# A change to a kernel

A Trainium2 kernel in Tile. Each change is traced through the code before it is run; then its result is given, and at the end why.

## The inputs

From the reference program:

~~~python
D_MODEL = 1024
BATCH = 1
SEQ = 256
DEPTH = 2
N_A_LAYERS = DEPTH // 2
N_B_LAYERS = DEPTH - N_A_LAYERS
EPS = 1e-6
PLE_DIM = 256
D_FF = ((8 * D_MODEL // 3 + 255) // 256) * 256
A_KEY_DIM = 128
A_HEADS = D_MODEL // A_KEY_DIM
A_VAL_DIM = D_MODEL // A_HEADS
A_WIDTH = A_HEADS * A_KEY_DIM
A_CHUNK = 64
B_HEADS = 16
B_NOPE = 128
B_ROPE = 64
B_VDIM = 128
B_Q_LORA = 512
B_KV_LORA = 256
Q_BLOCK = 128
ROPE_THETA = 10000.0
HEAD_DIM = 64
MOBA_HEADS = D_MODEL // (2 * HEAD_DIM)
NSA_HEADS = D_MODEL // (2 * HEAD_DIM)
NSA_KV_GROUPS = 2
NSA_HPG = NSA_HEADS // NSA_KV_GROUPS
MOBA_BLOCK = 256
MOBA_TOPK = 3
CMP_LEN = 32
CMP_STRIDE = 16
SLC_BLOCK = 64
SLC_TOPN = 16
WINDOW = 512
Q_CHUNK = 128
RMS_EPS = 1e-6
NEG = -1e9
FORCE_BONUS = 1e4
MOBA_W = MOBA_HEADS * HEAD_DIM
NSA_W = NSA_HEADS * HEAD_DIM
KV_W = NSA_KV_GROUPS * HEAD_DIM
SPLITS = [MOBA_W] * 4 + [NSA_W] + [KV_W] * 6 + [3 * NSA_HEADS] + [NSA_W]
D_IN = sum(SPLITS)
_drawn_inputs = setup_inputs
def setup_inputs(seed=0):
    out = dict(first_inputs(seed))
    for name, value in second_inputs(seed + 1).items():
        if name != "x":
            out[name + "_2"] = value
    return out
def setup_inputs(seed=0):
    import zlib
    import numpy as np
    out = dict(_drawn_inputs(seed))
    spreads = {}
    factors = {'a_out_gain': 4.461,
     'kv_norm_in': 8.0,
     'kv_latent_norm': 8.0,
     'b_q_norm': 8.0,
     'b_ada_2': 2.849,
     'pe_k_2': 8.0}
    for name, (base, spread) in spreads.items():
        noise = np.random.default_rng([zlib.crc32(name.encode()), seed]).standard_normal(out[name].shape)
        drawn = base * np.exp(spread * noise) if base else spread * noise
        out[name] = __import__('jax').numpy.asarray(drawn.astype(out[name].dtype))
    for name, factor in factors.items():
        out[name] = (out[name] * factor).astype(out[name].dtype)
    return out
~~~

## The kernel

This version passes the check below. Parts that the changes do not touch are left out, as marked.

~~~python
import math
from contextlib import ExitStack, contextmanager
import numpy as np
import concourse.bass as bass
import concourse.tile as tile
from concourse import bass_isa
from concourse import mybir
from concourse._compat import with_exitstack
F32 = mybir.dt.float32
F32R = mybir.dt.float32r
BF = mybir.dt.bfloat16
I32 = mybir.dt.int32
AF = mybir.ActivationFunctionType
OP = mybir.AluOpType
AX = mybir.AxisListType
D = 1024
FF = 2816
EPS = 1e-6
BIG = 2.0 ** 100
NEGM = -1e30
# ... lines 21 to 26 stand in the diff
    1008981770, 1005959600, 1001931932, 998911607, 995049016, 991652109, 988353832, 984533390,
    981668463, 977573004, 974350870, 970790693, 967166816, 964208661, 960132947, 957076594]
C_DIST, C_DISTC, C_OKC, C_INVF, C_SGN, C_ID, C_MASK, C_COLS = (
    0, 384, 414, 416, 417, 418, 546, 1314)
def constants():
# ... lines 32 to 35 left out
    for i, m in enumerate((1, 2, 4, 8, 16)):
# ... lines 37 to 45 left out
    for a in range(2):
# ... lines 47 to 49 left out
        c[:, C_OKC + a] = tt >= 31
# ... lines 51 to 57 left out
class Builder:
    def __init__(self, ctx, tc, a, stop=None):
        self.tc, self.nc, self.a, self.stop = tc, tc.nc, a, stop
        pool = lambda n, b, **k: ctx.enter_context(tc.tile_pool(name=n, bufs=b, **k))
# ... lines 62 to 66 left out
        self.t2p = pool("t2", 5)
        self.h32p = pool("h32", 2)
        self.junkp = pool("junk", 1)
        self.t1p = pool("t1", 3)
        self.pp = pool("P", 4)
        self.ptp = pool("PT", 2)
        self.biasp = pool("bias", 2)
# ... lines 74 to 92 stand in the diff
        return self.t4(dt, name).rearrange("p (k n) -> p k n", k=k)
    def t4hl(self, name):
        return [self.t4v(4, F32R, name) for _ in range(2)]
    def t2(self, dt=F32, name="t2"):
        return self.t2p.tile([128, 512], dt, name=name, tag="t2")
    def t1(self, dt=F32, name="t1"):
        return self.t1p.tile([128, 256], dt, name=name, tag="t1")
    def prob(self):
# ... lines 101 to 114 stand in the diff
        for view, ap in parts:
            nc.sync.dma_start(out=view(raw), in_=ap)
        if self.then:
# ... lines 118 to 121 left out
        for k in range(0, nk, per):
# ... lines 123 to 125 left out
            for src, dst in order or [(lambda r: r,) * 2]:
                x = src(raw[:, k:k + m])
                nc.scalar.copy(out=dst(hl[0]), in_=x)
# ... lines 129 to 131 left out
    def kunit(self, w, k0, nk, c0, n, **how):
        ap = w[k0 * 128:(k0 + nk) * 128, c0:c0 + n].rearrange("(k p) n -> p k n", p=128)
        return self.unit([(lambda r: r, ap)], nk, n, **how)
    @staticmethod
# ... lines 136 to 144 stand in the diff
    @contextmanager
    def group(self, on=True):
        self.ngrp += 1
        keep, self.grp = self.grp, self.ngrp if on else self.grp
        yield
# ... lines 150 to 159 stand in the diff
        for _, fn in due:
            fn()
    def weave(self, main, extra):
        keep, self.steps = self.steps, []
# ... lines 164 to 167 left out
        self.steps = keep
        k = 0
        for i, m in enumerate(ms):
            self.steps.append(m)
            while k < len(es) and (k + 1) * n <= (i + 1) * len(es) + n // 2:
                self.steps.append(es[k])
                k += 1
    def flush(self):
        st, W, wait = self.steps, {}, []
        n = len(st)
        def load(j):
            if j < n:
                W[j] = st[j].load() if st[j].load else None
        begun = set()
        def begin(j, t):
            if st[j].first and (j, t) not in begun:
                begun.add((j, t))
                st[j].first(t)
        def second():
            j = wait.pop(0)
            w = W.pop(j)
            if st[j].tok:
                begin(j, 1)
                st[j].tok(1, w)
                self.event()
            if st[j].joint:
                st[j].joint(w)
                self.event()
        for j in range(AHEAD):
            load(j)
        for i in range(n):
            g = st[i].grp
            if st[i].tok:
                begin(i, 0)
                st[i].tok(0, W[i])
                self.event()
            load(i + AHEAD)
            wait.append(i)
            last = g is not None and (i + 1 == n or st[i + 1].grp != g)
            while wait and (last or len(wait) > LAG) and (last or g is None or st[wait[0]].grp != g):
                if last and len(wait) == 1 and i + 1 < n:
                    begin(i + 1, 0)
                second()
        while wait:
# ... lines 212 to 217 stand in the diff
        self.idt = const.tile([128, 128], F32, name="idt")
        nc.scalar.dma_start(out=self.idt, in_=a["consts"][:, C_ID:C_ID + 128])
        self.X = [const.tile([128, D], F32, name=f"X{t}") for t in range(2)]
# ... lines 221 to 231 left out
    def setup_rest(self):
        nc, a = self.nc, self.a
        self.C = self.const.tile([128, C_ID], F32, name="C")
        nc.scalar.dma_start(out=self.C, in_=a["consts"][:, :C_ID])
# ... lines 236 to 240 left out
    def columns(self, name, rows):
        nc = self.nc
        R, o = self.t1(name="rows")[:, :128], 0
        for n, pat in rows:
            ap = self.a[n].rearrange(pat, **({"r": 2} if "r" in pat else {"p": 128}))
            nc.scalar.dma_start(out=R[o:o + ap.shape[0]], in_=ap)
            self.go[n] = name, o
            o += ap.shape[0]
        ps = self.tr()[:, :o]
# ... lines 250 to 255 left out
    def stat(self, t, g, ss):
        junk = self.junkp.tile([128, 512], BF, name="junk", tag="junk")
        self.nc.scalar.activation(out=junk, in_=self.X[t][:, g * 512:(g + 1) * 512], func=AF.Square, scale=D ** -0.5,
                                  accum_out=ss[:, g:g + 1])
    def after(self, t, g, nxt):
# ... lines 261 to 276 left out
        ss = self.ss[t]
# ... lines 278 to 287 left out
        self.src[t] = X
# ... lines 289 to 295 left out
    def rsqrt(self, ss, w=1):
# ... lines 297 to 304 left out
    def rstd(self, src, n):
        junk, ss = self.junkp.tile([128, 512], BF, name="junk", tag="junk"), self.small(1, "ss")
        self.nc.scalar.activation(out=junk[:, :n], in_=src, func=AF.Square, scale=n ** -0.5, accum_out=ss)
        return self.rsqrt(ss)
    def put_T(self, t, src, nk, outs, shift=None):
# ... lines 310 to 328 left out
        self.nc.scalar.copy(out=dst[0], in_=src)
        self.nc.vector.tensor_tensor(out=dst[1], in0=src, in1=dst[0], op=OP.subtract)
    def norm(self, t, gains, shift=None, more=()):
        with self.tc.high_priority(offset=HPT):
            self.put_T(t, self.src[t], 8, list(more) + [(gains, self.hT_dst)], shift)
        return self.r[t]
    def tsl(self, v, k, t):
        return [x[:, k, t * 128:(t + 1) * 128] for x in v]
    def ffn(self, l, j, nxt, r=None):
# ... lines 338 to 340 left out
        S = {} if r is None else r
        def aT(k, t):
            return self.tsl(S["aT", k // 4], k % 4, t)
        def first(t):
            S["r", t] = self.norm(t, gains)
        def put(t, c, u, m):
            ps = self.tr().rearrange("p (k n) -> p k n", k=4)
            for k in range(m):
                nc.tensor.transpose(ps[:, k], u[:, k * 128:(k + 1) * 128], self.idt)
# ... lines 350 to 352 left out
        for c in range(6):
            n = 512 if c < 5 else 256
            nk = 1024 // n
            for k0 in range(0, 8, nk):
                def load(c=c, k0=k0, n=n, nk=nk):
                    parts = []
                    for g in range(2):
                        ap = w1[k0 * 128:(k0 + nk) * 128, g * FF + c * 512:g * FF + c * 512 + n]
                        parts.append((lambda r, g=g: r.rearrange("p k (g n) -> p k g n", g=2)[:, :, g],
                                      ap.rearrange("(k p) n -> p k n", p=128)))
# ... lines 363 to 369 stand in the diff
                        for g, ps in enumerate(banks):
                            self.mm3(ps, self.tsl(self.hT, k0 + k, t), self.cols(w[k], slice(g * 512, (g + 1) * 512)),
                                     k0 + k == 0, k0 + k == 7)
                    if k0 + nk == 8:
                        s, u = self.t2(name="sil"), self.t2(name="au")
                        with self.tc.high_priority(offset=60):
                            nc.scalar.activation(out=s[:, :n], in_=gu[0], func=AF.Silu, scale=S["r", t])
# ... lines 377 to 381 left out
        self.out_proj(22, lambda kp: self.kunit(w2, kp * 2, 2, 0, D), aT, self.residual(0.5, nxt))
    def residual(self, f, nxt="plain"):
        def fin(t, ps):
            X = self.X[t]
            for g in range(2):
                s = slice(g * 512, (g + 1) * 512)
                if f == 1.0:
                    self.nc.vector.tensor_tensor(out=X[:, s], in0=ps[g], in1=X[:, s], op=OP.add)
                else:
                    self.nc.vector.scalar_tensor_tensor(out=X[:, s], in0=ps[g], scalar=f, in1=X[:, s],
                                                        op0=OP.mult, op1=OP.add)
                self.after(t, g, nxt)
        return fin
    def out_proj(self, nk, load, aT, fin, last=2):
        S = {}
# ... lines 397 to 403 stand in the diff
                                 kp == 0 and k == 0, end and k == 1)
                if end:
                    with self.tc.high_priority(offset=60):
                        fin(t, S[t])
            if kp == nk // 2 - last:
                self.ngrp += 1
            keep, self.grp = self.grp, self.ngrp if kp >= nk // 2 - last else self.grp
            self.add(lambda kp=kp: load(kp), tok)
            self.grp = keep
    def act_gemm(self, w, c0, n, fin, first=None, K=8, h=None, **how):
        S = {}
        h = h or (lambda k, t: self.tsl(self.hT, k, t))
        per = min(K, 2048 // n)
        k0 = 0
        while k0 < K:
            nk = min(per, K - k0)
            def tok(t, wt, k0=k0, nk=nk):
                if k0 == 0:
                    S[t] = self.acc()
# ... lines 423 to 425 left out
                if k0 + nk == K:
                    with self.tc.high_priority(offset=60):
                        fin(t, S[t])
            self.add(lambda k0=k0, nk=nk: self.kunit(w, k0, nk, c0, n, **how), tok,
                     first=first if k0 == 0 else None)
            k0 += nk
    def ple(self, l, nxt):
        nc, a = self.nc, self.a
        S = {}
        gains = self.gcol("norm_gains", l * 32 + 24, 8)
        def load_in():
            S["p"] = self.t4(name="pt")[:, :512].rearrange("p (t n) -> p t n", t=2)
            nc.scalar.dma_start(out=S["p"], in_=a["p"][l, 0].rearrange("(t p) n -> p t n", p=128))
            S["pT"] = self.t4v(4, F32R, "pT")
            return self.kunit(a["ple_w_in"][l], 0, 2, 0, D)
        def first_in(t):
            if t:
                return
            for t in range(2):
                ps = self.tr().rearrange("p (k n) -> p k n", k=4)
                for k in range(2):
                    nc.tensor.transpose(ps[:, k], S["p"][:, t, k * 128:(k + 1) * 128], self.idt)
                S["pT", t] = [S["pT"][:, 2 * i:2 * i + 2, t * 128:(t + 1) * 128] for i in range(2)]
# ... lines 449 to 455 stand in the diff
                    self.mm3(ps[g], [x[:, k] for x in S["pT", t]], self.cols(w[k], s), k == 0, k == 1)
                nc.scalar.copy(out=S["in", t][:, s], in_=ps[g])
        def fin(g):
            def f(t, ps):
                s = slice(g * 512, (g + 1) * 512)
                sg, y = self.t2(name="sg"), self.t2(name="y")
                nc.scalar.activation(out=sg, in_=ps, func=AF.Sigmoid, scale=S["r", t])
                nc.vector.tensor_tensor(out=y, in0=S["in", t][:, s], in1=sg, op=OP.mult)
                nc.vector.tensor_tensor(out=self.X[t][:, s], in0=self.X[t][:, s], in1=y, op=OP.add)
                self.after(t, g, nxt)
# ... lines 466 to 468 left out
        self.add(load_in, tok_in, first=first_in)
        with self.group():
            self.act_gemm(a["ple_w_gate"][l], 0, 512, fin(0), first=first)
            self.act_gemm(a["ple_w_gate"][l], 512, 512, fin(1), spare=True)
    def lower_bounds(self):
# ... lines 474 to 476 left out
        mx = self.small(8, "mx")
        e = self.small(16, "e01")
        nc.vector.tensor_tensor(out=mx, in0=l0, in1=l1, op=OP.max)
        nc.vector.tensor_tensor(out=e[:, :8], in0=l0, in1=mx, op=OP.subtract)
        nc.vector.tensor_tensor(out=e[:, 8:], in0=l1, in1=mx, op=OP.subtract)
        nc.scalar.activation(out=e, in_=e, func=AF.Exp)
        nc.vector.tensor_tensor(out=lb[:, 16:24], in0=e[:, :8], in1=e[:, 8:], op=OP.add)
        nc.vector.reciprocal(out=lb[:, 16:24], in_=lb[:, 16:24])
        nc.vector.tensor_tensor(out=lb[:, 0:8], in0=e[:, :8], in1=lb[:, 16:24], op=OP.mult)
        nc.vector.tensor_scalar(out=lb[:, 8:16], in0=lb[:, 0:8], scalar1=-1.0, scalar2=1.0, op0=OP.mult, op1=OP.add)
    def hgrn(self):
        nc, a = self.nc, self.a
        w = a["a_w_in"][0]
        S = {"v": {}, "sg": {}, "fqk": {}, "og": {}}
# ... lines 491 to 496 left out
            def f(t, ps):
                if t == 0:
                    S["v", hg] = self.t4v(2, name="v")
                nc.scalar.copy(out=S["v", hg][:, t], in_=ps)
            return f
        def fin_g(hg):
            def f(t, ps):
                if t == 0:
                    S["sg", hg] = self.t4v(2, name="sg")
                nc.scalar.activation(out=S["sg", hg][:, t], in_=ps, func=AF.Sigmoid)
# ... lines 507 to 533 left out
        def chain(hg):
# ... lines 535 to 548 left out
            def keep(t, ps, lev, wide=False):
                for b, r in enumerate(halves):
                    c = slice(0, 128) if wide and b == 0 else r
                    n = c.stop - c.start
                    nc.vector.copy_predicated(out=accs[t].rearrange("p (h n) -> p h n", h=4)[r, :, c],
                                              mask=S["masks"][r, lev, c][:, None, :].to_broadcast([64, 4, n]),
# ... lines 555 to 596 left out
        def outs(hg):
            accs, sx = S["st", hg]
            S["og"][hg] = self.t4hl("og")
            for t in range(2):
# ... lines 601 to 606 left out
                sq, ss, o = self.t2(name="sq"), self.small(4, "ss4"), self.t2(name="o")
# ... lines 608 to 614 left out
        def put(hg, t, ov):
            pt = self.tr().rearrange("p (k n) -> p k n", k=4)
# ... lines 617 to 649 left out
        for name, turn in (("cosT", 0.25), ("sinT", 0.0)):
# ... lines 651 to 674 left out
    def shared_kv(self):
        nc, a, const = self.nc, self.a, self.const
        S = {}
# ... lines 678 to 686 left out
        def fin(t, ps):
# ... lines 688 to 694 left out
        def put(t, c):
            self.put_T(t, c, 2, [(self.gcol("kv_latent_norm", 0, 2), lambda g: self.ckvT)])
            if t == 1:
                pt = self.tr()[:, :256]
                for u in range(2):
                    nc.tensor.transpose(pt[:, u * 128:(u + 1) * 128], S["c", u][:, 256:384], self.idt)
                self.rope(pt, 1.0, self.krT)
        with self.group():
            self.act_gemm(a["kv_w_down"], 0, 320, fin, first=first, h=lambda k, t: self.tsl(kvT[k // 4 * 4], k % 4, t))
        return S
    def exps(self, ps, bias, P, rs, more=0):
        nc = self.nc
        mx = self.small(2, "mx")
        for t, s in enumerate((slice(0, 128), slice(128, 384))):
            o = s.start + (t + 1) * more
            nc.vector.tensor_tensor_reduce(out=P[:, s], in0=ps[:, o:o + s.stop - s.start], in1=bias[:, s], scale=-1.0,
                                           scalar=3e38, op0=OP.add, op1=OP.min, accum_out=mx[:, t:t + 1])
            nc.scalar.activation(out=P[:, s], in_=P[:, s], func=AF.Exp, scale=-1.0, bias=mx[:, t:t + 1],
                                 accum_out=rs[:, t:t + 1])
    def scaled(self, P, r):
        for t, s in enumerate((slice(0, 128), slice(128, 384))):
            self.nc.vector.tensor_scalar(out=P[:, s], in0=P[:, s], scalar1=r[:, t:t + 1], scalar2=None, op0=OP.mult)
    def softmax(self, ps, bias):
        P, rs, ri = self.prob()[:, :384], self.small(2, "rs"), self.small(2, "ri")
        self.exps(ps, bias, P, rs)
        self.nc.vector.reciprocal(out=ri, in_=rs)
        self.scaled(P, ri)
# ... lines 722 to 727 stand in the diff
        PT = self.ptp.tile([128, 384], F32, name="PT", tag="PT")
        nc.scalar.copy(out=PT, in_=pt)
        return PT
    def mla(self):
        nc, a = self.nc, self.a
        S = {}
        gains = self.gcol("norm_gains", 32 + 8, 8)
        cqT = [x[:, 0:4] for x in self.hT]
        def make_mask(_):
            cmask = S["mask"] = self.t4(name="cmask")[:, :384]
            nc.vector.tensor_scalar(out=cmask, in0=self.C[:, C_DIST:C_DIST + 384], scalar1=1e6, scalar2=NEGM,
# ... lines 739 to 741 left out
        def fin_dq(t, ps):
            c = self.t2(name="cq")
            nc.scalar.activation(out=c, in_=ps, func=AF.Copy, scale=S["r", t])
# ... lines 745 to 747 left out
        scale = 192.0 ** -0.5
        def kv_up(g):
            def tok(t, w):
                if t == 0:
                    S["V", g] = self.t4(name="V").rearrange("p (t n) -> p t n", t=2)
                ps = self.acc()
                for k in range(2):
                    self.mm3(ps.rearrange("p (h n) -> p h n", h=4), self.tsl(self.ckvT, k, t),
                             [x.rearrange("p (h c n) -> p h c n", h=4, c=2)[:, :, 1] for x in w[k]], k == 0, k == 1)
                nc.vector.tensor_copy(out=S["V", g][:, t], in_=ps)
            def joint(w):
                KT = S["K", g] = self.t4(name="KT").rearrange("p (h n) -> p h n", h=4)
                for h2 in range(2):
                    ps = self.acc()
                    for i in range(2):
                        for k in range(2):
                            c = (2 * h2 + i) * 256
                            self.mm3(ps[:, i * 256:(i + 1) * 256], self.cols(w[k], slice(c, c + 128)),
                                     [x[:, k] for x in self.ckvT], k == 0, k == 1)
                    nc.vector.tensor_copy(out=KT[:, 2 * h2:2 * h2 + 2], in_=ps.rearrange("p (h n) -> p h n", h=2))
            return tok, joint
        def load_q(c0):
            src = lambda r: r.rearrange("p k (h n) -> p k h n", h=2)
            order = [(lambda r: src(r)[:, :, :, 0:128], lambda r: src(r[:, :, 0:256])),
                     (lambda r: src(r)[:, :, :, 128:192], lambda r: src(r[:, :, 256:384]))]
            ap = a["b_w_uq"][0][:, c0:c0 + 384].rearrange("(k p) n -> p k n", p=128)
            return self.unit([(lambda r: r, ap)], 4, 384, order)
        def q_up(g, h2):
            def joint(w):
                qT = self.t2(name="qT").rearrange("p (h n) -> p h n", h=2)
                ps = self.acc()
                for i in range(2):
                    for k in range(4):
                        self.mm3(ps[:, i * 256:(i + 1) * 256], self.cols(w[k], slice(i * 128, i * 128 + 128)),
                                 [x[:, k] for x in cqT], k == 0, k == 3)
                nc.scalar.activation(out=qT, in_=ps.rearrange("p (h n) -> p h n", h=2), func=AF.Copy, scale=scale)
                pr = self.acc()[:, :256]
                for k in range(4):
# ... lines 786 to 795 stand in the diff
            for t, o, nk in ((0, 0, 128), (1, 128, 256)):
                s = slice(t * 128, (t + 1) * 128)
                for i in range(2):
# ... lines 799 to 805 stand in the diff
                    vs = slice((2 * h2 + i) * 128, (2 * h2 + i + 1) * 128)
                    self.mm(po[:, i], V[:, 0, vs], PT[i][:, 0:256], True, False)
                    self.mm(po[:, i, 128:], V[:, 1, vs], PT[i][:, 256:384], False, True)
# ... lines 809 to 815 stand in the diff
        up(0)
        with self.group():
            self.act_gemm(a["b_w_dq"][0], 0, 512, fin_dq, first=first)
        self.add(None, None, make_mask)
        up(1)
        for g in range(4):
            if g > 1:
# ... lines 823 to 831 stand in the diff
        self.mod = {}
    def ada(self, l):
        nc, a = self.nc, self.a
        S = {}
        w = a["w_ada_2"][l]
        def load(c, kp):
            if c == 0 and kp == 0:
                S["acc"] = {}
            if kp == 0:
                S["acc"][c] = self.t4(name="ada")
                nc.gpsimd.memset(S["acc"][c], 0.0)
                nc.scalar.dma_start(out=S["acc"][c][0:1], in_=a["b_ada_2"][l:l + 1, c * 1024:(c + 1) * 1024])
            raw = self.rawp.tile([128, 2048], F32, name="raw", tag="raw")
            ap = w[kp * 256:(kp + 1) * 256, c * 1024:(c + 1) * 1024].rearrange("(k p) n -> p k n", p=128)
            nc.sync.dma_start(out=raw.rearrange("p (k n) -> p k n", k=2), in_=ap)
            return raw
        def joint(c, kp):
            def f(raw):
                s = S["acc"][c]
                for k in range(2):
                    nc.vector.scalar_tensor_tensor(out=s, in0=raw[:, k * 1024:(k + 1) * 1024],
                                                   scalar=self.cs[:, kp * 2 + k:kp * 2 + k + 1], in1=s,
                                                   op0=OP.mult, op1=OP.add)
            return f
        def total(c):
            tot = self.t4(name="tot")
            nc.gpsimd.partition_all_reduce(tot, S["acc"][c], 128, bass_isa.ReduceOp.add)
            if c == 2:
                GP = self.t4(name="GP")
                nc.scalar.dma_start(out=GP, in_=a["g_post_2"][l:l + 1].to_broadcast([128, D]))
# ... lines 862 to 876 left out
    def bias(self, slope):
        b = self.biasp.tile([128, 416], F32, name="bias", tag="bias")[:, :414]
        self.nc.gpsimd.tensor_scalar(out=b, in0=self.C[:, C_DIST:C_DIST + 414], scalar1=-(2.0 ** -(slope + 1)),
                                     scalar2=1.0, op0=OP.mult, op1=OP.mult)
        return b
    def scores(self, ps, q, k, more=0):
# ... lines 883 to 885 left out
    def layer2(self, l):
        nc, a = self.nc, self.a
        w, w_out = a["w_in_2"][l], a["w_out_2"][l]
        S = {}
        fm = {}
        def first(t):
            G, sh, _ = self.mod[l]
# ... lines 893 to 900 left out
        for k0, nk in ((0, 3), (3, 3), (6, 2)):
            def tok(t, wt, k0=k0, nk=nk):
# ... lines 903 to 908 left out
                if k0 == 6:
                    vv = S["v", t] = self.t2(name="vsw")
                    nc.vector.tensor_copy(out=vv[:, :304], in_=S["vv", t][:, :304])
                    gt = S["gt", t] = self.miscp.tile([128, 24], F32, name="gates", tag=f"gates{t}")
# ... lines 913 to 935 left out
        def pair_unit(c0):
            parts, order = [], []
            for g in range(2):
                parts.append((lambda r, g=g: r[:, :, g * 128:(g + 1) * 128],
                              w[:, c0 + g * 256:c0 + g * 256 + 128].rearrange("(k p) n -> p k n", p=128)))
                order.append((lambda r, g=g: r[:, :, g * 128:(g + 1) * 128].rearrange("p k (i n) -> p k i n", i=2),
                              lambda r, g=g: r.rearrange("p k (i g n) -> p k i g n", g=2, i=2)[:, :, :, g]))
            return self.unit(parts, 8, 256, order)
        def load_cmp():
            S["w1"] = []
            w2 = S["w2"] = self.miscp.tile([128, 128], F32, name="w2", tag="w2")
            for b, (n1, n2) in enumerate((("w_ck1_2", "w_ck2_2"), ("w_cv1_2", "w_cv2_2"))):
                w1 = self.t4(name="w1").rearrange("p (j n) -> p j n", j=16)
                nc.scalar.dma_start(out=w1, in_=a[n1][l].rearrange("(j p) n -> p j n", p=128))
                S["w1"].append(w1)
                for i in range(2):
                    nc.scalar.dma_start(out=w2[b * 64:(b + 1) * 64, i * 64:(i + 1) * 64], in_=a[n2][l])
            return self.kunit(w, 0, 8, 2560, 256)
        def cmp(wt):
            ps = two(wt)
            wins = []
            for b, pe in enumerate(("pe_k_2", "pe_v_2")):
                KD = self.t4(name="KD")[:, :514].rearrange("p (g n) -> p g n", g=2)
                for g in range(2):
                    src = ps[g * 64:(g + 1) * 64, b]
                    nc.scalar.copy(out=KD[0:64, g, 1:257], in_=src)
                    nc.scalar.copy(out=KD[64:128, g, 0:256], in_=src)
                kv = KD[:, :, 1:257].rearrange("p g (i j two) -> p g i j two", i=16, two=2)[:, :, :, :, 0]
                W = self.t2(name="win").rearrange("p (a j g i) -> p a j g i", a=2, j=8, g=2)
                for h in range(2):
                    for g in range(2):
                        nc.vector.tensor_tensor(
# ... lines 968 to 975 stand in the diff
                    self.mm(pp[r].rearrange("p (g i) -> p g i", g=2), S["w1"][b][:, j], wins[b][:, h, j % 8, :, h:h + 15],
                            j == 0, j == 15)
            u, z = [self.miscp.tile([128, 30], F32, name=n, tag=n) for n in ("gu", "gz")]
            nc.vector.tensor_copy(out=u, in_=pp)
            nc.vector.tensor_tensor(out=z, in0=u, in1=u, op=OP.mult)
            nc.vector.tensor_scalar(out=z, in0=z, scalar1=0.044715, scalar2=1.0, op0=OP.mult, op1=OP.add)
            nc.vector.tensor_tensor(out=z, in0=z, in1=u, op=OP.mult)
# ... lines 983 to 988 stand in the diff
            for g, r in enumerate(rows):
                nc.vector.tensor_copy(out=S["keys"][0][r, :15], in_=pc[r, g * 15:(g + 1) * 15])
            pv = self.tr()
            for g in range(2):
                self.mm(pv[:15, g * 64:(g + 1) * 64], z[64:128, g * 15:(g + 1) * 15], w2[64:128, 0:64])
            vc = self.miscp.tile([16, 128], F32, name="vcmp", tag="vcmp")
            nc.vector.tensor_copy(out=vc[:15], in_=pv[:15, :128])
            S["cmp"] = vc
        self.add(load_cmp, None, cmp)
        def feat(name, h2, fn):
            def joint(wt):
                ps = two(wt)
                if h2 == 0:
                    fm[name] = self.t4v(4, name=name)
                fn(fm[name][:, 2 * h2:2 * h2 + 2], ps)
            return joint
        def ev_q(o, ps):
            nc.scalar.activation(out=o, in_=ps, func=AF.Copy, scale=0.125)
# ... lines 1007 to 1010 left out
        def put_y(k, po, z):
            if k % 4 == 0:
                S["y", k // 4] = self.t4hl("yT")
# ... lines 1014 to 1029 stand in the diff
                    self.mm(po[r], S["vm"][:, 0, vs[h]], PT[h][:, 0:256], True, False)
# ... lines 1031 to 1042 stand in the diff
            Pcs = [P[0][:, 384:414].rearrange("p (t n) -> p t n", t=2) for P in Ps]
            for b in range(2):
# ... lines 1045 to 1101 stand in the diff
                for g in range(2):
                    o = 512 + g * 256 + kp * 128
                    parts.append((lambda r, g=g: r[g * 64:(g + 1) * 64], w_out[o:o + 128].rearrange("(k p) n -> p k n", p=64)))
                return self.unit(parts, 2, D)
            return self.kunit(w_out, kp * 2 - 4, 2, 0, D, spare=True)
        def fin(t, ps):
            ss, z = self.small(2, "ssy"), []
            for g in range(2):
                junk = self.junkp.tile([128, 512], BF, name="junk", tag="junk")
                nc.scalar.activation(out=junk, in_=ps[g], func=AF.Square, scale=D ** -0.5, accum_out=ss[:, g:g + 1])
                z.append(self.t2(name="z"))
                nc.vector.tensor_tensor(out=z[g], in0=ps[g], in1=self.mod[l][2][:, g * 512:(g + 1) * 512], op=OP.mult)
            r = self.rsqrt((ss[:, 0:1], ss[:, 1:2]))
            for g in range(2):
# ... lines 1116 to 1122 stand in the diff
    b.out = out
    nc = tc.nc
    def done(name):
        if stop != name:
            return False
        b.flush()
        for t in range(2 if stop != "b1" else 0):
            nc.sync.dma_start(out=out[0, t * 128:(t + 1) * 128], in_=b.X[t])
        return True
    late = lambda f: (lambda: b.add(None, None, lambda _: f()))
    b.weave(lambda: b.ffn(0, 0, "pre"), lambda: [late(f)() for f in (b.setup_rest, b.lower_bounds)])
    if done("ffn00"):
        return
    b.hgrn()
    if done("mix0"):
        return
    b.weave(lambda: b.ffn(0, 1, "plain"), late(b.rope_tables))
    if done("ffn01"):
        return
    b.ple(0, "plain")
    if done("ple0"):
        return
    r = b.shared_kv()
    b.add(None, None, lambda _: b.ada_start())
    b.weave(lambda: b.ffn(1, 0, "plain", r), lambda: b.ada(0))
    if done("ffn10"):
        return
    b.mla()
    if done("mix1"):
        return
    b.weave(lambda: b.ffn(1, 1, "plain"), lambda: b.ada(1))
# ... lines 1154 to 1161 stand in the diff
    b.layer2(1)
    b.flush()
_INS = ['x', 'p', 'positions', 'norm_gains', 'ffn_w_in', 'ffn_w_out', 'ple_w_gate', 'ple_w_in', 'a_w_in',
        'a_lb_logits', 'a_out_gain', 'a_w_out', 'kv_norm_in', 'kv_w_down', 'kv_latent_norm', 'kv_w_up', 'b_w_dq',
        'b_q_norm', 'b_w_uq', 'b_w_out', 'final_norm', 'c_2', 'w_ada_2', 'b_ada_2', 'g_pre_2', 'g_post_2', 'w_in_2',
        'w_out_2', 'pe_k_2', 'pe_v_2', 'w_ck1_2', 'w_ck2_2', 'w_cv1_2', 'w_cv2_2']
def kernel(**inputs):
# ... lines 1169 to 1175 left out
    for name, v in arrays.items():
        a[name[3:-5]] = nc.dram_tensor(name, v.shape, mybir.dt.from_np(v.dtype), kind="ExternalInput").ap()
    out = nc.dram_tensor("out_0_dram", (1, 256, D), F32, kind="ExternalOutput").ap()
# ... lines 1179 to 1182 left out
~~~

## The check

Each version is built for the chip and then run in the instruction-level simulator with its race detector on. The run must end, and the outputs must be finite and agree with the reference within bounds. A version can fail by a data race, a semaphore race, a deadlock, NaN or inf, wrong values, a read of memory that it has not written, or a refusal by the build. The simulator fills memory that was never written with NaN and refuses most reads of bytes that still belong to an earlier tile. Tile gives a tile its slot at its first write; tiles of one tag take their slots in the order in which the code first writes them, while other ready work may be reordered; a deadlock over slots is found when the kernel is built.

## Change 1, to the kernel above

~~~diff
--- before.py
+++ after.py
@@ -21,6 +21,8 @@
 LAG = 1
 AHEAD = 2
 HPT = 60
+READY, SOFT, TURNED, WINS, SPACE = 9600, 16000, 4000, 20000, 19000
+AHEAD_OF = 150
 INV_FREQ = [
     1065353216, 1061157137, 1058010522, 1054337179, 1050798235, 1047712803, 1043732615, 1040747895,
     1036831949, 1033475085, 1030116802, 1026341397, 1023510243, 1019364175, 1016180025, 1012562930,
@@ -74,19 +76,11 @@
         self.smallp = pool("small", 12)
         self.miscp = pool("misc", 1)
         self.modp = pool("mod", 2)
-        self.banks = None
-        self.psum(4, 2)
-        ctx.callback(lambda: self.banks.close())
+        self.bankp = pool("bank", 8, space=bass.MemoryType.PSUM)
         self.steps, self.grp, self.ngrp, self.dq = [], None, 0, []
-        self.ss, self.r, self.src, self.pending = {}, {}, {}, None
+        self.clock, self.jobs, self.njobs, self.inside = 0, [], 0, False
+        self.ss, self.r, self.src = {}, {}, {}
         self.setup()
-    def psum(self, acc, att):
-        if self.banks:
-            self.banks.close()
-        self.banks, self.split_banks = ExitStack(), att > 2
-        self.accp, self.attp, self.trp = [
-            self.banks.enter_context(self.tc.tile_pool(name=n, bufs=b, space=bass.MemoryType.PSUM))
-            for n, b in (("acc", acc), ("att", att), ("tr", 8 - acc - att))]
     def t4(self, dt=F32, name="t4"):
         return self.t4p.tile([128, 1024], dt, name=name, tag="t4")
     def t4v(self, k, dt=F32, name="t4"):
@@ -101,14 +95,14 @@
         return self.pp.tile([128, 416], F32, name="P", tag="P")
     def small(self, n, name="sm"):
         return self.smallp.tile([128, 16], F32, name=name, tag="sm")[:, :n]
-    def acc(self, t=0):
-        if t and self.split_banks:
-            return self.att()
-        return self.accp.tile([128, 512], F32, name="acc", tag="acc")
+    def bank(self, name):
+        return self.bankp.tile([128, 512], F32, name=name, tag="bank")
+    def acc(self):
+        return self.bank("acc")
     def att(self):
-        return self.attp.tile([128, 512], F32, name="att", tag="att")
+        return self.bank("att")
     def tr(self):
-        return self.trp.tile([128, 512], F32, name="tr", tag="tr")
+        return self.bank("tr")
     def unit(self, parts, nk, n, order=None, spare=False, pool=False):
         nc = self.nc
         raw = self.rawp.tile([128, 2048], F32, name="raw", tag="raw")[:, :nk * n].rearrange("p (k n) -> p k n", k=nk)
@@ -136,9 +130,12 @@
     def cols(w, s):
         return [x[:, s] for x in w]
     def mm3(self, out, l, r, first, last):
+        self.poll()
+        self.clock += 3 * (r[0].free_size() + 32)
         for i, (x, y) in enumerate(((0, 0), (0, 1), (1, 0))):
             self.nc.tensor.matmul(out, lhsT=l[x], rhs=r[y], start=first and i == 0, stop=last and i == 2)
     def mm(self, out, l, r, start=True, stop=True):
+        self.clock += 4 * r.free_size() * max(l.shape[0], 64) * max(l.free_size(), 64) // 128 ** 2
         self.nc.tensor.matmul(out, lhsT=l, rhs=r, start=start, stop=stop)
     def add(self, load=None, tok=None, joint=None, first=None):
         self.steps.append(Step(load, tok, joint, first, self.grp))
@@ -150,10 +147,21 @@
         self.grp = keep
     def later(self, fn, age=1):
         self.dq.append([age, fn])
-    def run_pending(self):
-        if self.pending:
-            f, self.pending = self.pending, None
-            f()
+    def at(self, cols, fn):
+        self.njobs += 1
+        self.jobs.append((self.clock + cols, self.njobs, fn))
+    def run_job(self):
+        job = min(self.jobs, key=lambda j: j[:2])
+        self.jobs.remove(job)
+        keep, self.inside = self.inside, True
+        job[2]()
+        self.inside = keep
+    def poll(self):
+        while not self.inside and self.jobs and min(j[0] for j in self.jobs) <= self.clock:
+            self.run_job()
+    def until(self, done):
+        while not done():
+            self.run_job()
     def event(self):
         due = [d for d in self.dq if d[0] <= 0]
         self.dq = [[d[0] - 1, d[1]] for d in self.dq if d[0] > 0]
@@ -212,6 +220,7 @@
             second()
         while self.dq:
             self.event()
+        self.until(lambda: not self.jobs)
         self.steps = []
     def setup(self):
         nc, a, const = self.nc, self.a, self.const
@@ -363,7 +372,7 @@
                     return self.unit(parts, nk, 2 * n)
                 def tok(t, w, c=c, k0=k0, n=n, nk=nk):
                     if k0 == 0:
-                        ps = [self.acc(t) for _ in range(2 * n // 512)]
+                        ps = [self.acc() for _ in range(2 * n // 512)]
                         S["ps", t] = ps, [ps[0][:, :n], ps[-1][:, -n:]]
                     banks, gu = S["ps", t]
                     for k in range(nk):
@@ -397,7 +406,7 @@
         for kp in range(nk // 2):
             def tok(t, w, kp=kp):
                 if kp == 0:
-                    S[t] = [self.acc(t) for _ in range(2)]
+                    S[t] = [self.acc() for _ in range(2)]
                 end = kp == nk // 2 - 1
                 for g, k in ((0, 0), (0, 1), (1, 0), (1, 1)) if end else ((0, 0), (1, 0), (0, 1), (1, 1)):
                     self.mm3(S[t][g], aT(kp * 2 + k, t), self.cols(w[k], slice(g * 512, (g + 1) * 512)),
@@ -449,7 +458,7 @@
                 self.split(ps[:, :2], S["pT", t])
         def tok_in(t, w):
             S["in", t] = self.t4(name="pin")
-            ps = [self.acc(t) for _ in range(2)]
+            ps = [self.acc() for _ in range(2)]
             for g in range(2):
                 s = slice(g * 512, (g + 1) * 512)
                 for k in range(2):
@@ -722,6 +731,7 @@
         return P
     def pT_of(self, P):
         nc = self.nc
+        self.clock += 3 * 256
         pt = self.tr()[:, :384]
         for k in range(3):
             nc.tensor.transpose(pt[:, k * 128:(k + 1) * 128], P[:, k * 128:(k + 1) * 128], self.idt)
@@ -786,10 +796,9 @@
                     self.mm3(pr, self.cols(w[k], slice(256, 384)), [x[:, k] for x in cqT], k == 0, k == 3)
                 qr = self.t1(name="qr")
                 self.rope(pr, scale, qr)
-                attend(g, h2, qT, qr)
+                self.at(READY, lambda: attend(g, h2, qT, qr))
             return joint
         def attend(g, h2, qT, qr):
-            self.run_pending()
             KT, V = S["K", g], S["V", g]
             ps = [self.att()[:, :384] for _ in range(2)]
             rows = [slice(i * 64, (i + 1) * 64) for i in range(2)]
@@ -799,7 +808,12 @@
                     self.mm(ps[i][:, o:o + nk], qT[:, i, s], KT[:, 2 * h2 + i, :nk], True, False)
                 for i, r in enumerate(rows):
                     self.mm(ps[i][:, o:o + nk], qr[r, s], self.krT[r, :nk], False, True)
-            PT = [self.pT_of(self.softmax(p, S["mask"])) for p in ps]
+            with self.tc.high_priority(offset=AHEAD_OF):
+                P = [self.softmax(p, S["mask"]) for p in ps]
+            PT = []
+            def turn():
+                PT.extend(self.pT_of(p) for p in P)
+                self.at(TURNED, out)
             def out():
                 po = self.att().rearrange("p (h n) -> p h n", h=2)
                 for i in range(2):
@@ -809,7 +823,8 @@
                 if h2 == 0:
                     S["o", g] = self.t4hl("oT")
                 self.split(po, [x[:, 2 * h2:2 * h2 + 2] for x in S["o", g]])
-            self.pending = out
+                S["done", g * 2 + h2] = True
+            self.at(SOFT, turn)
         def up(g):
             tok, joint = kv_up(g)
             self.add(lambda: self.kunit(a["kv_w_up"], 0, 2, g * 1024, 1024), tok, joint)
@@ -823,9 +838,10 @@
                 up(g)
             for h2 in range(2):
                 self.add(lambda g=g, h2=h2: load_q(g * 768 + h2 * 384), None, q_up(g, h2))
-        self.add(None, None, lambda _: self.run_pending())
-        self.out_proj(16, lambda kp: self.kunit(a["b_w_out"][0], kp * 2, 2, 0, D),
-                      lambda k, t: self.tsl(S["o", k // 4], k % 4, t), self.residual(1.0))
+        def oT(k, t):
+            self.until(lambda: ("done", k // 2) in S)
+            return self.tsl(S["o", k // 4], k % 4, t)
+        self.out_proj(16, lambda kp: self.kunit(a["b_w_out"][0], kp * 2, 2, 0, D), oT, self.residual(1.0))
     def ada_start(self):
         self.cs = self.const.tile([128, 8], F32, name="cs")
         self.nc.scalar.activation(out=self.cs, in_=self.gcol("c_2", 0, 8), func=AF.Silu)
@@ -968,8 +984,10 @@
                             out=W[:, h, :, g].rearrange("p j i -> p i j"), in0=kv[:, g],
                             in1=self.gcol(pe, l * 16 + 8 * h, 8)[:, None, :].to_broadcast([128, 16, 8]), op=OP.add)
                 wins.append(W)
+            self.at(WINS, lambda: hidden(wins))
+        rows = [slice(b * 64, (b + 1) * 64) for b in range(2)]
+        def hidden(wins):
             pp = self.tr()[:, :30]
-            rows = [slice(b * 64, (b + 1) * 64) for b in range(2)]
             for j in range(16):
                 for b, r in enumerate(rows):
                     h = j // 8
@@ -983,6 +1001,8 @@
             nc.scalar.activation(out=z, in_=z, func=AF.Tanh, scale=math.sqrt(2.0 / math.pi))
             nc.vector.tensor_scalar(out=z, in0=z, scalar1=1.0, scalar2=0.5, op0=OP.add, op1=OP.mult)
             nc.vector.tensor_tensor(out=z, in0=z, in1=u, op=OP.mult)
+            self.at(TURNED, lambda: keys_of(z))
+        def keys_of(z):
             pc = self.tr()
             w2 = S["w2"]
             self.mm(pc[:, :30], w2[0:64], z[0:64])
@@ -1014,16 +1034,18 @@
             y = self.t1(name="y32")
             nc.vector.tensor_tensor(out=y, in0=po, in1=z, op=OP.mult)
             self.split(y, [x[:, k % 4] for x in S["y", k // 4]])
+            S["done", k] = True
         def moba(i):
             q, k = fm["qm"], fm["km"]
-            self.run_pending()
             PT = []
-            rows = [slice(h * 64, (h + 1) * 64) for h in range(2)]
             ps = [self.att()[:, :384] for _ in rows]
             self.scores(ps, [q[r, i] for r in rows], [k[r, i] for r in rows])
-            for h, r in enumerate(rows):
-                PT.append(self.pT_of(self.softmax(ps[h], self.bias(2 * i + h))))
+            with self.tc.high_priority(offset=AHEAD_OF):
+                P = [self.softmax(ps[h], self.bias(2 * i + h)) for h in range(2)]
             vs = [slice((2 * i + h) * 64, (2 * i + h + 1) * 64) for h in range(2)]
+            def turn():
+                PT.extend(self.pT_of(p) for p in P)
+                self.at(TURNED, out)
             def out():
                 po = self.att()[:, :256]
                 for h, r in enumerate(rows):
@@ -1031,12 +1053,11 @@
                 for h, r in enumerate(rows):
                     self.mm(po[r, 128:], S["vm"][:, 1, vs[h]], PT[h][:, 256:384], False, True)
                 put_y(i, po, fm["zm"][:, i])
-            self.pending = out
+            self.at(SOFT, turn)
         def nsa(i):
-            self.run_pending()
+            self.until(lambda: "cmp" in S)
             q = fm["qn"]
             vc = S["cmp"]
-            rows = [slice(g * 64, (g + 1) * 64) for g in range(2)]
             bias = [self.bias(4 * g + i) for g in range(2)]
             rs, ri = [[self.small(6, n) for _ in rows] for n in ("rs6", "ri6")]
             Ps = [[self.prob() for _ in range(2)] for _ in rows]
@@ -1045,57 +1066,69 @@
                 ps = [self.att() for _ in rows]
                 more = 15 * (b == 0)
                 self.scores(ps, [q[r, i] for r in rows], [S["keys"][b][r] for r in rows], more)
+                with self.tc.high_priority(offset=AHEAD_OF):
+                    if b == 0:
+                        for g in range(2):
+                            mx = self.small(2, "mxc")
+                            for t in range(2):
+                                nc.vector.tensor_tensor_reduce(out=Pcs[g][:, t], in0=ps[g][:, 143 * t:143 * t + 15],
+                                                               in1=bias[g][:, 384 + 15 * t:399 + 15 * t], scale=-1.0,
+                                                               scalar=3e38, op0=OP.add, op1=OP.min,
+                                                               accum_out=mx[:, t:t + 1])
+                                nc.scalar.activation(out=Pcs[g][:, t], in_=Pcs[g][:, t], func=AF.Exp, scale=-1.0,
+                                                     bias=mx[:, t:t + 1], accum_out=rs[g][:, 4 + t:5 + t])
+                    for g in range(2):
+                        self.exps(ps[g], bias[g], Ps[g][b], rs[g][:, 2 * b:2 * b + 2], more)
+            with self.tc.high_priority(offset=AHEAD_OF):
+                for g in range(2):
+                    nc.vector.reciprocal(out=ri[g], in_=rs[g])
+                    nc.vector.tensor_tensor(out=ri[g][:, 4:6], in0=ri[g][:, 4:6], in1=self.C[:, C_OKC:C_OKC + 2],
+                                            op=OP.mult)
+                    rv = ri[g].rearrange("p (b t) -> p b t", t=2)
+                    for t in range(2):
+                        gt = S["gt", t][:, (4 * g + i) * 3:(4 * g + i) * 3 + 3]
+                        nc.vector.tensor_tensor(out=rv[:, 0:2, t], in0=rv[:, 0:2, t], in1=gt[:, 1:3], op=OP.mult)
+                        nc.vector.tensor_tensor(out=rv[:, 2:3, t], in0=rv[:, 2:3, t], in1=gt[:, 0:1], op=OP.mult)
+                    for b in range(2):
+                        self.scaled(Ps[g][b], ri[g][:, 2 * b:2 * b + 2])
+                    nc.vector.tensor_tensor(out=Pcs[g], in0=Pcs[g], in1=ri[g][:, 4:6, None].to_broadcast([128, 2, 15]),
+                                            op=OP.mult)
+            O = {}
+            def turn(b):
+                O[b] = [self.pT_of(Ps[g][b]) for g in range(2)]
                 if b == 0:
+                    pt = self.tr()[:15].rearrange("p (g n) -> p g n", g=2)
                     for g in range(2):
-                        mx = self.small(2, "mxc")
                         for t in range(2):
-                            nc.vector.tensor_tensor_reduce(out=Pcs[g][:, t], in0=ps[g][:, 143 * t:143 * t + 15],
-                                                           in1=bias[g][:, 384 + 15 * t:399 + 15 * t], scale=-1.0,
-                                                           scalar=3e38, op0=OP.add, op1=OP.min, accum_out=mx[:, t:t + 1])
-                            nc.scalar.activation(out=Pcs[g][:, t], in_=Pcs[g][:, t], func=AF.Exp, scale=-1.0,
-                                                 bias=mx[:, t:t + 1], accum_out=rs[g][:, 4 + t:5 + t])
-                for g in range(2):
-                    self.exps(ps[g], bias[g], Ps[g][b], rs[g][:, 2 * b:2 * b + 2], more)
-            for g in range(2):
-                nc.vector.reciprocal(out=ri[g], in_=rs[g])
-                nc.vector.tensor_tensor(out=ri[g][:, 4:6], in0=ri[g][:, 4:6], in1=self.C[:, C_OKC:C_OKC + 2], op=OP.mult)
-                rv = ri[g].rearrange("p (b t) -> p b t", t=2)
-                for t in range(2):
-                    gt = S["gt", t][:, (4 * g + i) * 3:(4 * g + i) * 3 + 3]
-                    nc.vector.tensor_tensor(out=rv[:, 0:2, t], in0=rv[:, 0:2, t], in1=gt[:, 1:3], op=OP.mult)
-                    nc.vector.tensor_tensor(out=rv[:, 2:3, t], in0=rv[:, 2:3, t], in1=gt[:, 0:1], op=OP.mult)
-                for b in range(2):
-                    self.scaled(Ps[g][b], ri[g][:, 2 * b:2 * b + 2])
-                nc.vector.tensor_tensor(out=Pcs[g], in0=Pcs[g], in1=ri[g][:, 4:6, None].to_broadcast([128, 2, 15]),
-                                        op=OP.mult)
-            PT = [[self.pT_of(Ps[g][b]) for g in range(2)] for b in range(2)]
-            pt = self.tr()[:15].rearrange("p (g n) -> p g n", g=2)
-            for g in range(2):
-                for t in range(2):
-                    nc.tensor.transpose(pt[:, g, t * 128:(t + 1) * 128], Pcs[g][:, t], self.idt)
-            PTc = self.t2(name="PTc").rearrange("p (g n) -> p g n", g=2)[:15]
-            nc.scalar.copy(out=PTc, in_=pt)
-            def out():
-                po = self.att()[:, :256]
-                for b in range(2):
-                    vs = [slice(b * 152 + g * 64, b * 152 + (g + 1) * 64) for g in range(2)]
-                    for g, r in enumerate(rows):
-                        self.mm(po[r], S["v", 0][:, vs[g]], PT[b][g][:, 0:256], b == 0, False)
-                    for g, r in enumerate(rows):
-                        self.mm(po[r, 128:], S["v", 1][:, vs[g]], PT[b][g][:, 256:384], False, False)
+                            nc.tensor.transpose(pt[:, g, t * 128:(t + 1) * 128], Pcs[g][:, t], self.idt)
+                    O["c"] = self.t2(name="PTc").rearrange("p (g n) -> p g n", g=2)[:15]
+                    nc.scalar.copy(out=O["c"], in_=pt)
+                self.at(TURNED, lambda: out(b))
+            def out(b):
+                if b == 0:
+                    O["po"] = self.att()[:, :256]
+                po, PT = O["po"], O[b]
+                vs = [slice(b * 152 + g * 64, b * 152 + (g + 1) * 64) for g in range(2)]
                 for g, r in enumerate(rows):
-                    self.mm(po[r], vc[:15, r], PTc[:, g], False, True)
+                    self.mm(po[r], S["v", 0][:, vs[g]], PT[g][:, 0:256], b == 0, False)
+                for g, r in enumerate(rows):
+                    self.mm(po[r, 128:], S["v", 1][:, vs[g]], PT[g][:, 256:384], False, False)
+                if b == 0:
+                    turn(1)
+                    return
+                for g, r in enumerate(rows):
+                    self.mm(po[r], vc[:15, r], O["c"][:, g], False, True)
                 put_y(4 + i, po, fm["zn"][:, i])
-            self.pending = out
+            self.at(2 * SOFT, lambda: turn(0))
         for h2 in range(2):
             for nm, c0, ev in (("qn", 2048, ev_q), ("zn", 3352, ev_z)):
                 self.add(lambda c=c0 + h2 * 128: pair_unit(c), None, feat(nm, h2, ev))
-            self.add(None, None, lambda _, h2=h2: [nsa(2 * h2 + i) for i in range(2)])
+            self.add(None, None, lambda _, h2=h2: [self.at(READY + i * SPACE, lambda i=i: nsa(2 * h2 + i)) for i in range(2)])
         for h2 in range(2):
             for nm, c0, ev in (("qm", 0, ev_q), ("km", 512, ev_k), ("zm", 1536, ev_z)):
                 self.add(lambda c=c0 + h2 * 256: self.kunit(w, 0, 8, c, 256), None, feat(nm, h2, ev))
-            self.add(None, None, lambda _, h2=h2: [moba(2 * h2 + i) for i in range(2)])
-        self.add(None, None, lambda _: self.run_pending())
+            self.add(None, None, lambda _, h2=h2: [self.at(READY + i * SPACE // 2, lambda i=i: moba(2 * h2 + i))
+                                                   for i in range(2)])
         def load_out(kp):
             if kp < 2:
                 parts = []
@@ -1116,7 +1149,10 @@
                 X = self.X[t][:, g * 512:(g + 1) * 512]
                 nc.vector.scalar_tensor_tensor(out=X, in0=z[g], scalar=r, in1=X, op0=OP.mult, op1=OP.add)
                 self.after(t, g, "out" if l else "pre")
-        self.out_proj(8, load_out, lambda k, t: self.tsl(S["y", 1 - k // 4], k % 4, t), fin, 4)
+        def yT(k, t):
+            self.until(lambda: ("done", (k + 4) % 8) in S)
+            return self.tsl(S["y", 1 - k // 4], k % 4, t)
+        self.out_proj(8, load_out, yT, fin, 4)
 @with_exitstack
 def kernel_body(ctx, tc, a, out, stop=None):
     b = Builder(ctx, tc, a, stop)
@@ -1154,8 +1190,6 @@
     b.ple(1, "final")
     if done("ple1"):
         return
-    b.flush()
-    b.psum(3, 3)
     b.layer2(0)
     if done("b0"):
         return
~~~

### Trace

1. Inventory, in diff order.
- Constants READY, SOFT, TURNED, WINS, SPACE, AHEAD_OF are added.
- Three PSUM pools become one pool "bank", 8 slots, one tag; `acc`, `att`, `tr` all draw from it.
- `mm3` polls and advances `clock`; `mm` and `pT_of` only advance it.
- `at`, `run_job`, `poll`, `until` replace `run_pending`; `flush` drains the jobs.
- ffn, out_proj and ple call `self.acc()` without t.
- MLA: attend becomes a job, followed by turn and out; `oT` waits for "done".
- Compression splits into cmp, hidden and keys_of.
- moba and nsa become jobs with turn and out; nsa holds its four P tiles across jobs.
- `yT` waits for "done"; `b.flush()` and `b.psum(3, 3)` go.

2. PSUM total. The skill pages give 8 banks of 2 KiB per partition; [128, 512] fp32 is one bank, so 8 slots fit exactly. The `banks` ExitStack and its only printed uses go together. No build refusal arises here.

3. New names. `rows` in layer2 is now defined after cmp's body, at layer2 level, before any job runs; hidden, keys_of, moba and nsa read it as a closure, with the old slices 0:64 and 64:128. `S["cmp"]` is set last in keys_of, and nsa opens with `self.until(lambda: "cmp" in S)`. The two `S["done", ...]` writers cover k = 0..7 in both projections: MLA writes `g * 2 + h2` and reads `k // 2`; layer2 writes i and 4 + i and reads `(k + 4) % 8`. These close. The closure `lambda: attend(g, h2, qT, qr)` binds values per joint call, so no late binding.

4. Do a job's jobs nest wrongly? `poll` checks `not self.inside`, and `run_job` sets `inside`, so a poll within a job runs nothing. `until` inside nsa may run another job, which is harmless when "cmp" is already present. Compression: hidden is due 20000 after cmp and keys_of 4000 after hidden. The h2=0 qn and zn units then add the clock computed in step 6, 27648, beyond cmp, plus hidden's 32 products of about 60 each. So keys_of, near cmp + 26200, precedes the h2=0 nsa step.

5. MLA slots. An attend takes 2 P tiles. Its own products add about 3072 + 1536 = 4608, so turn is due about 20600 after attend begins. One q_up adds 12 mm3 of 3*(256+32) = 864, that is 10368, plus the attend's 4608, so attends sit roughly 15000 apart. Two attends, 4 P tiles, are open before the first turn; the pool `pool("P", 4)` holds them, and the third attend comes later than that turn. The two PT of a turn are read by out 4000 later, ahead of the next turn. No cycle appears here.

6. nsa clock by hand. Let T be the clock when the h2=0 nsa step runs. A feature unit is `two(wt)`, whose body is left out; its output is indexed `ps[g * 64:(g + 1) * 64, b]` with 256 tokens per b, and K is 8 chunks, so it is taken as 16 mm3 of 864 = 13824. The body of `scores` is also left out; 64-row q by 414 and 384 columns through `mm` gives 2 per column, two rows: 1656 + 1536 = 3192 per nsa.
- nsa(0) due T+9600, runs at the poll with T+10368, ends T+13560. Its `self.at(2 * SOFT, lambda: turn(0))` is due T+45560.
- nsa(1) due T+28600, runs inside the zn h2=1 unit (main work 25408 of 27648), adds 3192.
- The h2=1 nsa step runs at T + 27648 + 6384 = T+34032, so nsa(2) is due T+43632.
- `min(self.jobs, ...)` takes the smaller due time, so nsa(2), due 43632, is run before nsa(0)'s turn(0), due 45560. It fires during the qm unit. Were the hidden scores to count less, nsa(2) would be due earlier still; the order holds while one nsa adds less than 5120.

7. P tiles under that order. Question: can nsa(1) fill its P before nsa(0) turns? nsa allocates `Ps = [[self.prob() for _ in range(2)] for _ in rows]`, four tiles of tag "P", and the pool has 4 slots. nsa(0)'s four are read last by `O[b] = [self.pT_of(Ps[g][b]) ...]` in turn(0) and turn(1). So every P write of nsa(1), beginning with `out=Pcs[g][:, t]` which lies in `P[0][:, 384:414]`, waits for nsa(0)'s transposes. By itself this resolves if those transposes can be scheduled ahead, since they allocate no P.

8. Do those transposes have what they need? `pT_of` takes `pt = self.tr()[:, :384]`, a tile of tag "bank". Its first write comes in the code after all earlier bank tiles have had theirs. Bank tiles in order:
- nsa(1): `ps = [self.att() for _ in rows]` for b = 0 and b = 1, four banks. Each is written by scores and released only after `tensor_tensor_reduce` reads it into a P tile. All four wait on P.
- the qm unit's bank: evacuated into `fm["qm"]`, then released.
- nsa(2): four more banks, waiting on P tiles queued behind nsa(1)'s.
That is 4 + 4 = 8, the whole pool.

9. Then nsa(0)'s turn(0) asks for a ninth bank. It waits for a release by nsa(1)'s or nsa(2)'s exps; those wait for a P slot; the P slots wait for turn(0)'s transposes. `with self.tc.high_priority(offset=AHEAD_OF)` changes the priority of exps, not the slot they lack. Reordering other ready work does not help: the pt tile cannot take its slot before the ones written ahead of it in the code. The cycle closes at P and bank together. The old code emitted nsa(0)'s four pT_of within nsa(0), before nsa(1) asked for P.

10. Remaining places. moba is emitted later and meets the same pools. The open accumulation in `po` for nsa keeps its own bank tile, so no other group's start flag clears it. Engine rules: GpSimd gains no PSUM operand; the transposes go to PSUM and are copied by ScalarE, as an engine that reads PSUM may.

11. Weighing. The names, "done" indices and bank space close. The finding of step 9 depends on the clock order nsa(2) before turn(0), with a margin of about 1900 counts, and on two left-out bodies whose shapes are inferred from printed uses. A slot cycle is met when the kernel is built, ahead of any value. The forecast is a deadlock in the first layer2, between tag "P" (4 slots) and tag "bank" (8 slots).

Verdict before the run: it deadlocks (chance of passing: 22 in 100).

### Result

The version deadlocked.

~~~text
DeadlockException: Deadlock detected!
Tile bias_10552 (needed by I-10553, InstTensorScalarPtr from kernel.py::895) is waiting for a slot of tag 'bias' (without tag= or offset=, a tile's tag is its name) of pool 'bias' (bufs=2); all of that tag's slots are held by bias_10422, bias_10424.
Tile P_10430 (needed by I-10441, InstCustomDveAnt from kernel.py::1074) is waiting for a slot of tag 'P' (without tag= or offset=, a tile's tag is its name) of pool 'P' (bufs=4); all of that tag's slots are held by P_10288, P_10289, P_10290, P_10291.
Tile whi_10869 (needed by I-10871, InstTensorCopy from kernel.py::122) is waiting for a slot of tag 'whi' (without tag= or offset=, a tile's tag is its name) of pool 'whi' (bufs=7); all of that tag's slots are held by whi_10371, whi_10375, whi_10507, whi_10511, whi_10663, whi_10667, whi_10865.
Tile tr_10628 (needed by I-10629, InstMatmult from kernel.py::737) is waiting for a slot of tag 'bank' of pool 'bank' (bufs=8); all of that tag's slots are held by att_10434, att_10435, att_10460, att_10461, att_10564, att_10565, att_10590, att_10591.
Tile raw_11246 (needed by I-11247, InstDMACopy from kernel.py::110) is waiting for a slot of tag 'raw' (without tag= or offset=, a tile's tag is its name) of pool 'raw' (bufs=3); all of that tag's slots are held by raw_10863, raw_10999, raw_11150.
If the tiles on a line above must be live at the same time, raise bufs= for their tag or give some of them another tag.
  line 1213, in kernel: with tile.TileContext(nc) as tc:
~~~

## Trying a fix

Step 9 found it. P_10288 to P_10291 are nsa(0)'s, P_10430 is nsa(1)'s; att_10434 to att_10461 and att_10564 to att_10591 are the eight banks, and tr_10628 is turn(0)'s ninth. A repair must emit a holder's transposes before the next user of "P" starts.

~~~diff
--- before.py
+++ after.py
@@ -80,4 +80,5 @@
         self.steps, self.grp, self.ngrp, self.dq = [], None, 0, []
         self.clock, self.jobs, self.njobs, self.inside = 0, [], 0, False
+        self.held, self.queue = False, []
         self.ss, self.r, self.src = {}, {}, {}
         self.setup()
@@ -157,4 +158,12 @@
         job[2]()
         self.inside = keep
+    def claim(self, fn):
+        self.queue.append(fn)
+        if not self.held:
+            self.grant()
+    def grant(self):
+        self.held = bool(self.queue)
+        if self.held:
+            self.at(0, self.queue.pop(0))
     def poll(self):
         while not self.inside and self.jobs and min(j[0] for j in self.jobs) <= self.clock:
@@ -1046,4 +1055,5 @@
             def turn():
                 PT.extend(self.pT_of(p) for p in P)
+                self.grant()
                 self.at(TURNED, out)
             def out():
@@ -1116,4 +1126,5 @@
                 if b == 0:
                     turn(1)
+                    self.grant()
                     return
                 for g, r in enumerate(rows):
@@ -1124,9 +1135,12 @@
             for nm, c0, ev in (("qn", 2048, ev_q), ("zn", 3352, ev_z)):
                 self.add(lambda c=c0 + h2 * 128: pair_unit(c), None, feat(nm, h2, ev))
-            self.add(None, None, lambda _, h2=h2: [self.at(READY + i * SPACE, lambda i=i: nsa(2 * h2 + i)) for i in range(2)])
+            self.add(None, None, lambda _, h2=h2: [self.at(READY + i * SPACE,
+                                                           lambda i=i: self.claim(lambda: nsa(2 * h2 + i)))
+                                                   for i in range(2)])
         for h2 in range(2):
             for nm, c0, ev in (("qm", 0, ev_q), ("km", 512, ev_k), ("zm", 1536, ev_z)):
                 self.add(lambda c=c0 + h2 * 256: self.kunit(w, 0, 8, c, 256), None, feat(nm, h2, ev))
-            self.add(None, None, lambda _, h2=h2: [self.at(READY + i * SPACE // 2, lambda i=i: moba(2 * h2 + i))
+            self.add(None, None, lambda _, h2=h2: [self.at(READY + i * SPACE // 2,
+                                                           lambda i=i: self.claim(lambda: moba(2 * h2 + i)))
                                                    for i in range(2)])
         def load_out(kp):
~~~

In layer2 each nsa or moba now starts only after the previous holder's last transposes are emitted, so at most four P tiles are open and the ninth bank is never asked for behind blocked scores. A queued start always has a holder with a job pending, so until cannot run dry. Later nsa jobs keep "qn" and "zn" alive longer beside "qm", "km" and "zm"; the t4 pool's slot count is left out, and that is the main risk. Chance of passing: 72 in 100.

The patched version passed the check.

The run confirms that the deadlock is gone and that the later `nsa` jobs find the `t4` slots they need; the patched version was not run on a chip. The patch cures the fault, but orders more than needed: two `moba` jobs need only the four "P" slots together, yet they no longer overlap. The "must" in the text before the patch is therefore too strict: a next user of "P" may start first where the slots hold both. No run tested the `moba` hunk alone. MLA's attends remain spaced by the clock alone.

## Why change 1 failed

The deciding rule, stated for Tile, is that tiles of one tag are first written in code order, so a raised priority cannot move a later bank tile ahead of earlier ones that are blocked. Before the change, each `nsa` emitted its own `pT_of` calls before the next asked for "P", and `tr` drew from a pool of its own.

On a chip. The build stops while the instructions are being ordered, so no program exists and nothing reaches a chip.

The trace in hindsight. The forecast was right, and by the real cause. Steps 6 to 9 decided it: 3192 per `nsa`, 45560 against 43632, a margin of 1928, and 4 + 4 banks all recount.

Step 4 is false in "near cmp + 26200": hidden runs at 20736 and adds 1920, so keys_of is due at 26656 and runs at 26976; it still precedes T. Step 5's "roughly 15000 apart" counts one q_up with its attend and leaves out turn's 1536 and out's 3072; with them one period is 19584 where no `up(g)` falls between, and the conclusion stands. Step 6's "main work 25408" is the point where `nsa(1)` falls due; the poll that runs it comes at 25920, in the same unit. Step 7 is false in that `O[b]` reads all four P tiles last: the two tiles of b = 0 are read last by the transposes of `Pcs[g][:, t]`, also in `turn(0)`, so the wait is the same. Step 8 omits the bias tag, whose two slots also hold up `nsa(2)`.

Step 6 guessed the left-out bodies of `two` and `scores`; the eight held att tiles fit the order it derived, and the patched version, which forbids that order, passed.

To carry over. When transposes or other consumers are deferred by a clock, and separate PSUM pools are merged into one tag, lay out the emission order of the jobs and count, per tag, what earlier jobs still hold when the consumer that frees them asks for its own slot.
